# A change to a kernel

A Trainium2 kernel in Tile. Each change is traced through the code before it is run; then its result is given, and at the end why.

## The inputs

From the reference program:

~~~python
D_MODEL = 1024
BATCH = 1
SEQ = 512
DEPTH = 2
N_MIXERS = 3
BLOCK = 128
ROPE_THETA = 500000.0
ROPE_FRAC = 4
EPS = 1e-6
NEG_INF = -1e30
A_HEADS = 8
A_QK_DIM = 128
A_ROPE_DIM = A_QK_DIM // ROPE_FRAC
A_NOPE_DIM = A_QK_DIM - A_ROPE_DIM
A_V_DIM = 128
A_KV_RANK = 256
IDX_HEADS = 16
IDX_DIM = 64
TOPK_MAX = 256
B_HEADS = 16
B_KV_HEADS = 4
B_HEAD_DIM = 64
B_WINDOW = 128
C_HEADS = 8
C_HEAD_DIM = 128
C_BRANCHES = ((128, 1), (512, 4), (2048, 16))
MEM_LEN = 256
MEM_HEADS = 4
MEM_HEAD_DIM = 64
MEM_WIDTH = MEM_HEADS * MEM_HEAD_DIM
D_FF = 2816
CONV_WIDTH = 3
MIX_WIDTH = 1024
OUT_IN = MIX_WIDTH + MEM_WIDTH
A_SPLITS = (A_HEADS * A_QK_DIM, A_KV_RANK, A_ROPE_DIM, IDX_HEADS * IDX_DIM, IDX_DIM, IDX_HEADS, MEM_WIDTH)
B_SPLITS = (B_HEADS * B_HEAD_DIM, B_KV_HEADS * B_HEAD_DIM, B_KV_HEADS * B_HEAD_DIM, MEM_WIDTH)
C_SPLITS = (C_HEADS * C_HEAD_DIM, C_HEADS * C_HEAD_DIM, C_HEADS * C_HEAD_DIM, MEM_WIDTH)
N_A = len(range(0, DEPTH, N_MIXERS))
EXPAND = 2
def setup_inputs(seed=0):
    out = dict(first_inputs(seed))
    for name, value in second_inputs(seed + 1).items():
        if name != "x":
            out[name + "_2"] = value
    return out
def setup_inputs(seed=0):
    import zlib
    import numpy as np
    out = dict(_drawn_inputs(seed))
    spreads = {}
    factors = {'g_mem': 8.0,
     'a_kv_norm': 6.797,
     'b_sinks': 5.94,
     'f_conv_b': 2.875,
     'a_norm_2': 5.295,
     'kv_norm_2': 64.0,
     'cmp_pos_k_2': 58.858,
     'cmp_pos_v_2': 30.176,
     'b_norm_2': 64.0,
     'final_norm_2': 29.799,
     'g_ffn': 3.87}
    for name, (base, spread) in spreads.items():
        noise = np.random.default_rng([zlib.crc32(name.encode()), seed]).standard_normal(out[name].shape)
        drawn = base * np.exp(spread * noise) if base else spread * noise
        out[name] = __import__('jax').numpy.asarray(drawn.astype(out[name].dtype))
    for name, factor in factors.items():
        out[name] = (out[name] * factor).astype(out[name].dtype)
    return out
~~~

## The kernel

This version passes the check below. Parts that the changes do not touch are left out, as marked.

~~~python
from contextlib import ExitStack, contextmanager
import numpy as np
import concourse.bass as bass
import concourse.tile as tile
from concourse import mybir
from concourse._compat import with_exitstack
F32 = mybir.dt.float32
FR = mybir.dt.float32r
I32 = mybir.dt.int32
AF = mybir.ActivationFunctionType
ALU = mybir.AluOpType
AX = mybir.AxisListType
PSUM = bass.MemoryType.PSUM
S = 512
D = 1024
EPS = 1e-6
NEG = -1e30
FILL = -1e37
TAKEN = -3e38
THETA = 500000.0
SWAP8 = list(range(8, 16)) + list(range(0, 8)) + list(range(16, 32))
SWAP16 = list(range(16, 32)) + list(range(0, 16))
_COLS = {}
_n = 0
for _name, _w in (
    ("g_mix0", 8), ("g_mix1", 8), ("g_ffn0", 8), ("g_ffn1", 8), ("g_mem", 8), ("g_final", 8),
    ("a_norm", 8), ("kv_norm", 8), ("b_norm", 8), ("final_norm", 8), ("a_kv_norm", 2),
    ("fcw0", 66), ("fcw1", 66), ("fcb0", 22), ("fcb1", 22), ("scw", 48), ("sinks", 16),
    ("pos_k", 16), ("pos_v", 16), ("inv", 1), ("sgn", 1),
):
    _COLS[_name] = (_n, _w)
    _n += _w
NPAR = _n
ROW_OFF = [0, 128, 384, 768]
PT_OFF = [0, 512, 1024, 896]
WAIT = object()
LOADED = object()
class Queue:
    def __init__(self, kern):
        self.kern = kern
        self.tasks = []
    def add(self, gen, name=None):
        self.tasks.append([gen, name, 0])
    def advance(self, task):
        r = next(task[0])
        if r is LOADED:
            task[2] = 1
            return self.advance(task)
        task[2] += 1
        return r
    def ahead(self):
        if len(self.tasks) > 1 and self.tasks[0][2] > 3 and not self.tasks[1][2] and self.kern.wlive < 2:
            self.tasks[1][2] = 1
            r = next(self.tasks[1][0])
            assert r is LOADED or r is WAIT
    def step(self):
        for n, task in enumerate(self.tasks[:2]):
            try:
                if self.advance(task) is not WAIT:
                    self.ahead()
                    return True
            except StopIteration:
                self.tasks.pop(n)
                return True
        return False
    def fill(self, n):
        while n > 0 and self.tasks and self.step():
            n -= 1
    def until(self, name):
        n = 0
        while any(t[1] == name for t in self.tasks):
            n = 0 if self.step() else n + 1
            assert n < 100
    def drain(self):
        n = 0
        while self.tasks:
            n = 0 if self.step() else n + 1
            assert n < 100
def run(gen):
    for _ in gen:
        pass
def pipeline(heads, skew, queue, fill):
    n = len(heads)
    for i in range(-skew, n):
        if i + skew < n:
            heads[i + skew].scores()
        if i >= 0:
            heads[i].transpose()
        queue.fill(fill)
        if i >= 0:
            heads[i].values()
class Head:
    def __init__(self, scores, transpose, values):
        self.scores, self.transpose, self.values = scores, transpose, values
class Kern:
    def __init__(self, ctx, tc, d, out, npg=58):
        self.tc, self.nc, self.d, self.out = tc, tc.nc, d, out
        pool = lambda name, bufs, **kw: ctx.enter_context(tc.tile_pool(name=name, bufs=bufs, **kw))
        self.const = pool("const", 1)
        self.pgp = pool("pg", npg)
        self.wrp = pool("wr", 3)
        self.whp = pool("wh", 2)
        self.wlp = pool("wl", 2)
        self.smp = pool("sm", 24)
        self.ps_mm = pool("ps_mm", 2, space=PSUM)
        self.ps_s = pool("ps_s", 2, space=PSUM)
        self.ps_t = pool("ps_t", 2, space=PSUM)
        self.ps_o = pool("ps_o", 2, space=PSUM)
        self.wn = 0
        self.wlive = 0
        self.lo_dve = 0
        self.setup()
    @contextmanager
    def attention(self):
        with ExitStack() as es:
            for name, bufs in (("row", 3), ("pth", 2), ("ptl", 2), ("nsa", 1)):
                setattr(self, name + "p", es.enter_context(self.tc.tile_pool(name=name, bufs=bufs)))
            yield
    @contextmanager
    def more_pages(self, n):
        with self.tc.tile_pool(name="yp", bufs=n) as self.yp:
            self.yfree = n
            yield
    def ysplit(self, src):
        hl = []
        for _ in range(2):
            hl.append(self.yp.tile([128, S], FR, tag="y", name="y") if self.yfree else self.page(FR))
            self.yfree = max(0, self.yfree - 1)
        self.split(src, *hl)
        return hl
    def page(self, dt=F32):
        return self.pgp.tile([128, S], dt, tag="pg", name="pg")
    def sm(self, n, dt=F32):
        t = self.smp.tile([128, 16], dt, tag="sm", name="sm")
        return t[:, 0:n]
    def mmt(self):
        return self.ps_mm.tile([128, S], F32, tag="mm", name="mm")
    def st(self):
        return self.ps_s.tile([128, S], F32, tag="s", name="s")
    def tt(self):
        return self.ps_t.tile([128, S], F32, tag="t", name="t")
    def ot(self):
        return self.ps_o.tile([128, S], F32, tag="o", name="o")
    def col(self, name, i=0, n=1):
        c0, w = _COLS[name]
        return self.par[:, c0 + i:c0 + i + n]
    def split(self, src, hi, lo, he="A", le="V"):
        nc = self.nc
        if he == "A":
            nc.scalar.copy(out=hi, in_=src)
        else:
            nc.vector.tensor_copy(out=hi, in_=src)
        e = nc.vector if le == "V" else nc.gpsimd
        e.tensor_tensor(out=lo, in0=src, in1=hi.bitcast(F32), op=ALU.subtract)
    def mul(self, out, a, b, e="V"):
        (self.nc.vector if e == "V" else self.nc.gpsimd).tensor_tensor(out=out, in0=a, in1=b, op=ALU.mult)
    def add(self, out, a, b, e="V"):
        (self.nc.vector if e == "V" else self.nc.gpsimd).tensor_tensor(out=out, in0=a, in1=b, op=ALU.add)
    def mm(self, out, lhsT, rhs, start, stop):
        self.nc.tensor.matmul(out=out, lhsT=lhsT, rhs=rhs, start=start, stop=stop)
    def mm3(self, out, lh, ll, rh, rl, start, stop):
        self.mm(out, lh, rh, start, False)
        self.mm(out, lh, rl, False, False)
        self.mm(out, ll, rh, False, stop)
    def wload(self, dram, c0, cn):
        nc = self.nc
        raw = self.wrp.tile([128, 1024], F32, tag="wr", name="wr")
        nc.sync.dma_start(out=raw[:, 0:cn], in_=dram[:, c0:c0 + cn])
        hi = self.whp.tile([128, 1024], FR, tag="wh", name="wh")
        lo = self.wlp.tile([128, 1024], FR, tag="wl", name="wl")
        self.wn += 1
        dve = self.lo_dve and self.wn % self.lo_dve == 0
        self.split(raw[:, 0:cn], hi[:, 0:cn], lo[:, 0:cn], "A", "V" if dve else "P")
        return hi, lo
    def proj(self, *args, **kw):
        run(self.proj_g(*args, **kw))
    def proj_g(self, ps, dram, rhs, M=128, chunk=8, K=None):
        K = K or len(rhs)
        n = -(-K // chunk)
        per = -(-K // n)
        for c0 in range(0, K, per):
            cn = min(per, K - c0)
            wh, wl = self.wload(dram, c0 * M, cn * M)
            self.wlive += 1
            yield LOADED
            for k in range(cn):
                while c0 + k >= len(rhs):
                    yield WAIT
                rh, rl = rhs[c0 + k]
                sl = slice(k * M, (k + 1) * M)
                self.mm3(ps, wh[:, sl], wl[:, sl], rh, rl, c0 + k == 0, c0 + k == K - 1)
                if k == cn - 1:
                    self.wlive -= 1
                yield
    def setup(self):
        nc, const = self.nc, self.const
        self.par = const.tile([128, NPAR], F32, name="par")
        nc.sync.dma_start(out=self.par, in_=self.d["par"])
        self.ident = const.tile([128, 128], F32, name="ident")
        nc.gpsimd.memset(self.ident, 1.0)
        nc.gpsimd.affine_select(out=self.ident, in_=self.ident, pattern=[[1, 128]], compare_op=ALU.is_equal,
                                fill=0.0, base=0, channel_multiplier=-1)
        self.ones = const.tile([128, 128], F32, name="ones")
        nc.vector.memset(self.ones, 1.0)
        self.mhalf = const.tile([128, 4], F32, name="mhalf")
        nc.vector.memset(self.mhalf, -0.5)
        self.cmask = const.tile([128, S], F32, name="cmask")
        nc.gpsimd.memset(self.cmask, 0.0)
        nc.gpsimd.affine_select(out=self.cmask[:, 384:512], in_=self.cmask[:, 384:512], pattern=[[-1, 128]],
                                compare_op=ALU.is_ge, fill=NEG, base=0, channel_multiplier=1)
        self.bmask = const.tile([128, 256], F32, name="bmask")
        nc.gpsimd.memset(self.bmask, 0.0)
        nc.gpsimd.affine_select(out=self.bmask, in_=self.bmask, pattern=[[-1, 256]],
                                compare_op=ALU.is_ge, fill=NEG, base=128, channel_multiplier=1)
        nc.gpsimd.affine_select(out=self.bmask, in_=self.bmask, pattern=[[1, 256]],
                                compare_op=ALU.is_ge, fill=NEG, base=-1, channel_multiplier=-1)
        self.kmask = const.tile([128, 4, 32], F32, name="kmask")
        nc.gpsimd.memset(self.kmask, 0.0)
        nc.gpsimd.affine_select(out=self.kmask, in_=self.kmask, pattern=[[128, 4], [-16, 32]],
                                compare_op=ALU.is_ge, fill=NEG, base=-31, channel_multiplier=1)
    def rope_tables(self, posf):
        nc = self.nc
        twopi = 2.0 * np.pi
        c1 = 6.28125
        c2 = float(np.round((twopi - c1) * 2 ** 19) / 2 ** 19)
        c3 = float(np.float32(twopi - c1 - c2))
        magic = 12582912.0
        pi = float(np.nextafter(np.float32(np.pi), np.float32(0)))
        ang = self.page()
        nc.vector.tensor_scalar(out=ang, in0=posf, scalar1=self.col("inv"), scalar2=None, op0=ALU.mult)
        both = []
        for shift in (0.25, 0.0):
            k = self.page()
            nc.vector.tensor_scalar(out=k, in0=ang, scalar1=float(np.float32(1 / twopi)), scalar2=shift,
                                    op0=ALU.mult, op1=ALU.add)
            nc.vector.tensor_scalar(out=k, in0=k, scalar1=magic, scalar2=None, op0=ALU.add)
            nc.vector.tensor_scalar(out=k, in0=k, scalar1=-magic, scalar2=None, op0=ALU.add)
            r = self.page()
            for n, c in enumerate((c1, c2, c3)):
                nc.vector.scalar_tensor_tensor(out=r, in0=k, scalar=-c, in1=r if n else ang, op0=ALU.mult, op1=ALU.add)
            if shift:
                nc.vector.tensor_scalar(out=r, in0=r, scalar1=float(np.float32(np.pi / 2)), scalar2=None, op0=ALU.add)
            nc.vector.tensor_scalar(out=r, in0=r, scalar1=pi, scalar2=-pi, op0=ALU.min, op1=ALU.max)
            nc.scalar.activation(out=r, in_=r, func=AF.Sin)
            both.append(r)
        nc.vector.tensor_scalar(out=both[1], in0=both[1], scalar1=self.col("sgn"), scalar2=None, op0=ALU.mult)
        t16, t32 = [], []
        for n, src in enumerate(both):
            p = self.page()
            nc.scalar.copy(out=p[0:64], in_=src[0:64])
            nc.scalar.copy(out=p[64:128], in_=src[0:64])
            t16.append(p)
            p = self.page()
            nc.vector.memset(p[0:96], 1.0 - n)
            nc.scalar.copy(out=p[96:128], in_=src[96:128])
            t32.append(p)
        return t16, t32, both
    def sq_add(self, acc, src, g=None, last=False):
        nc = self.nc
        sq = self.page()
        kw = {} if g is None else {"scale": g}
        nc.scalar.activation(out=sq, in_=src, func=AF.Square, **kw)
        if acc is None:
            return sq
        self.add(acc, acc, sq, "V" if last else "P")
        return acc
    def ms_col(self, acc, nblk, scale, eps=EPS):
        nc = self.nc
        ps = self.st()
        accs = acc if isinstance(acc, list) else [acc]
        for i in range(nblk):
            for n, a in enumerate(accs):
                self.mm(ps[:, 2 * i:2 * i + 2], a[:, 128 * i:128 * i + 128], self.ones[:, 0:2], n == 0, n == len(accs) - 1)
        ms = self.sm(nblk)
        nc.vector.tensor_scalar(out=ms, in0=ps[:, 0:2 * nblk].rearrange("p (i two) -> p i two", two=2)[:, :, 0],
                                scalar1=scale, scalar2=eps, op0=ALU.mult, op1=ALU.add)
        return ms
    def rsqrt(self, ms):
        n = ms.shape[-1]
        rc = self.sm(n)
        self.nc.gpsimd.tensor_tensor(out=rc, in0=ms, in1=self.mhalf[:, 0:n], op=ALU.pow)
        return rc
    def bcast(self, rc):
        nc = self.nc
        n = rc.shape[-1]
        dg = self.page()
        dv = dg[:, 0:128 * n].rearrange("p (i t) -> p i t", i=n)
        self.mul(dv, self.ident[:, None, :].to_broadcast([128, n, 128]), rc.unsqueeze(2).to_broadcast([128, n, 128]))
        ps = self.st()
        self.mm(ps[:, 0:128 * n], self.ones, dg[:, 0:128 * n], True, True)
        rb = self.page()
        nc.scalar.copy(out=rb[:, 0:128 * n], in_=ps[:, 0:128 * n])
        return rb
    def stats(self, acc, nblk=4, scale=1.0 / D):
        rc = self.rsqrt(self.ms_col(acc, nblk, scale))
        return rc, self.bcast(rc)
    def stats_g(self, acc, n1, n2, nblk, scale, done):
        for _ in range(n1):
            yield WAIT
        rc = self.rsqrt(self.ms_col(acc, nblk, scale))
        for _ in range(n2):
            yield WAIT
        done(rc, self.bcast(rc))
    def gsplit(self, x, gname, k):
        nc = self.nc
        g = self.col(gname, k) if isinstance(gname, str) else gname[:, k:k + 1]
        hi, lo = self.page(FR), self.page(FR)
        nc.scalar.activation(out=hi, in_=x, func=AF.Copy, scale=g)
        nc.vector.scalar_tensor_tensor(out=lo, in0=x, scalar=g, in1=hi.bitcast(F32), op0=ALU.mult, op1=ALU.subtract)
        return hi, lo
    def scaled(self, cs, rb, e="V"):
        r = []
        for t in cs:
            p = self.page()
            self.mul(p, t, rb, e)
            r.append(p)
        return r
    def rope(self, ps, cs, masks=(SWAP8,)):
        nc = self.nc
        C, Sn = cs
        sh = self.page()
        n = 128 // len(masks)
        for i, m in enumerate(masks):
            nc.vector.stream_shuffle(out=sh[i * n:(i + 1) * n], in_=ps[i * n:(i + 1) * n], mask=m)
        q = self.page()
        self.mul(q, ps, C)
        self.mul(sh, sh, Sn)
        self.add(q, q, sh)
        return q
    def stack2(self, q, le="V"):
        nc = self.nc
        s0, s1 = self.page(FR), self.page(FR)
        e = nc.vector if le == "V" else nc.gpsimd
        nc.scalar.copy(out=s0[0:64], in_=q[0:64])
        nc.scalar.copy(out=s1[64:128], in_=q[64:128])
        e.tensor_tensor(out=s0[64:128], in0=q[0:64], in1=s0[0:64].bitcast(F32), op=ALU.subtract)
        e.tensor_tensor(out=s1[0:64], in0=q[64:128], in1=s1[64:128].bitcast(F32), op=ALU.subtract)
        return s0, s1
    def rep_split(self, k, r0, hi, lo):
        nc = self.nc
        src = k[r0:r0 + 64]
        o = 64 - r0
        nc.scalar.copy(out=hi[r0:r0 + 64], in_=src)
        nc.scalar.copy(out=hi[o:o + 64], in_=src)
        for b in (r0, o):
            nc.vector.tensor_tensor(out=lo[b:b + 64], in0=src, in1=hi[r0:r0 + 64].bitcast(F32), op=ALU.subtract)
    def score64(self, ps, qs, blk, kh, kl):
        t = slice(128 * blk, 128 * blk + 128)
        self.mm(ps, qs[:, t], kh, True, False)
        self.mm(ps, qs[:, t], kl, False, True)
    def normalise(self, row, r4, segs, e):
        nc = self.nc
        for i, (o, n) in enumerate(segs):
            r = r4[:, i:i + 1]
            if e == "P":
                self.mul(row[:, o:o + n], row[:, o:o + n], r.to_broadcast([128, n]), "P")
            else:
                nc.vector.tensor_scalar(out=row[:, o:o + n], in0=row[:, o:o + n], scalar1=r, scalar2=None, op0=ALU.mult)
    def transpose_rows(self, row, banks):
        nc = self.nc
        th = self.pthp.tile([128, 1280], FR, tag="pth", name="pth")
        tl = self.ptlp.tile([128, 1280], FR, tag="ptl", name="ptl")
        at = 0
        for blocks in banks:
            ps = self.tt()
            for b, o in enumerate(blocks):
                nc.tensor.transpose(out=ps[:, 128 * b:128 * b + 128], in_=row[:, o:o + 128], identity=self.ident)
            n = 128 * len(blocks)
            self.split(ps[:, 0:n], th[:, at:at + n], tl[:, at:at + n])
            at += n
        return th, tl
    CAUSAL_BANKS = [[ROW_OFF[i] for i in range(4)],
                    [ROW_OFF[i] + 128 for i in range(1, 4)] + [ROW_OFF[3] + 384],
                    [ROW_OFF[i] + 256 for i in range(2, 4)]]
    def causal_head(self, score, masks, scale, values, gate=None):
        nc = self.nc
        st = {}
        def scores():
            row = st["row"] = self.rowp.tile([128, 1280], F32, tag="row", name="row")
# ... lines 380 to 395 left out
            nc.vector.reciprocal(out=r4, in_=r4)
            if gate is not None:
                self.mul(r4, r4, gate)
            self.normalise(row, r4, [(ROW_OFF[i], 128 * (i + 1)) for i in range(4)], "P")
        def transpose():
            st["t"] = self.transpose_rows(st["row"], self.CAUSAL_BANKS)
        return Head(scores, transpose, lambda: values(*st["t"]))
    def pv64(self, o, blocks, start, stop):
        n = len(blocks)
        for b, (v, ph, pl, c, w) in enumerate(blocks):
            self.mm(o[:, c:c + w], v, ph, start and b == 0, False)
            self.mm(o[:, c:c + w], v, pl, False, stop and b == n - 1)
    def causal_blocks(self, vs, th, tl):
        return [(vs[j], th[:, PT_OFF[j]:PT_OFF[j] + 512 - 128 * j], tl[:, PT_OFF[j]:PT_OFF[j] + 512 - 128 * j],
                 128 * j, 512 - 128 * j) for j in range(4)]
    def o_add(self, dst, o):
        tmp = self.page()
        self.nc.scalar.copy(out=tmp[0:64], in_=o[64:128])
        self.add(dst, o[0:64], tmp[0:64])
    def fsplit(self, src, le="V"):
        hi, lo = self.page(FR), self.page(FR)
        self.split(src, hi, lo, "A", le)
        return hi, lo
    def mem_load(self):
        self.mem_raw = []
        for kk in range(4):
            p = self.page()
            self.nc.sync.dma_start(out=p.rearrange("p (a t) -> p a t", a=2),
                                   in_=self.d["memT"].rearrange("(k p) t -> p k t", p=128)[:, 2 * kk:2 * kk + 2, :])
            self.mem_raw.append(p)
    def mem_norm(self):
# ... lines 427 to 432 left out
        for kk in range(4):
            hi, lo = self.page(FR), self.page(FR)
            for a in range(2):
                sl = slice(256 * a, 256 * a + 256)
                g = self.col("g_mem", 2 * kk + a)
                nc.scalar.activation(out=hi[:, sl], in_=raw[kk][:, sl], func=AF.Copy, scale=g)
                nc.vector.scalar_tensor_tensor(out=lo[:, sl], in0=raw[kk][:, sl], scalar=g, in1=hi[:, sl].bitcast(F32),
                                               op0=ALU.mult, op1=ALU.subtract)
                hl.append((hi[:, sl], lo[:, sl]))
        self.mem_hl = hl
        def done(rc, rb):
            self.mem_rc, self.mem_rb = rc, rb
        yield from self.stats_g(acc, 4, 6, 2, 1.0 / D, done)
    def mem_kv(self, layer, done):
        nc = self.nc
        kh = [self.page(FR), self.page(FR)]
        kl = [self.page(FR), self.page(FR)]
        for t in range(2):
            ps = self.mmt()
            yield from self.proj_g(ps[:, 0:256], self.d["w_mem_k"][layer, t], self.mem_hl)
            km = self.page()
            self.mul(km[:, 0:256], ps[:, 0:256], self.mem_rb[:, 0:256])
            for a in range(2):
                sl = slice(256 * a, 256 * a + 256)
                self.rep_split(km[:, 0:256], 64 * a, kh[t][:, sl], kl[t][:, sl])
        vs = [self.page(FR) for _ in range(2)]
        chunks = [self.wload(self.d["w_mem_v"][layer], 1024 * c, 1024) for c in range(2)]
        self.wlive += 2
        yield LOADED
        for b in range(2):
            ps = self.mmt()
            t = slice(128 * b, 128 * b + 128)
            for kk in range(8):
                wh, wl = chunks[kk // 4]
                xh, xl = self.mem_hl[kk]
                w = slice(256 * (kk % 4), 256 * (kk % 4) + 256)
                self.mm3(ps[:, 0:256], xh[:, t], xl[:, t], wh[:, w], wl[:, w], kk == 0, kk == 7)
                if kk == 7:
                    self.wlive -= 1
                yield
            v = vs[b].rearrange("p (h two d) -> p h two d", h=4, two=2)
            src = ps[:, 0:256].rearrange("p (h d) -> p h d", h=4)
            rc = self.mem_rc[:, b:b + 1]
            nc.scalar.activation(out=v[:, :, 0, :], in_=src, func=AF.Copy, scale=rc)
            nc.vector.scalar_tensor_tensor(out=v[:, :, 1, :], in0=src, scalar=rc, in1=v[:, :, 0, :].bitcast(F32),
                                           op0=ALU.mult, op1=ALU.subtract)
        done(kh, kl, vs)
    def mem_heads(self, qm, kv, out):
# ... lines 481 to 484 left out
        def head(h):
            t, a = divmod(h, 2)
            sl = slice(256 * a, 256 * a + 256)
            st = {}
            def scores():
                row = st["row"] = self.rowp.tile([128, 1280], F32, tag="row", name="row")
                m4, l4, nm, r4 = self.sm(4), self.sm(4), self.sm(4), self.sm(4)
                for b in range(2):
                    ps = self.st()
                    for c in range(2):
                        self.score64(ps[:, 256 * c:256 * c + 256], qm[t][a], 2 * b + c, kh[t][:, sl], kl[t][:, sl])
                    nc.vector.tensor_reduce(out=m4[:, 2 * b:2 * b + 2], in_=ps.rearrange("p (a k) -> p a k", a=2),
                                            axis=AX.X, op=ALU.max)
# ... lines 498 to 505 left out
            def transpose():
                st["t"] = self.transpose_rows(st["row"], [[256 * i + 128 * j for i in range(4)] for j in range(2)])
            def values():
                th, tl = st["t"]
                o = self.ot()
                self.pv64(o, [(vs[j].rearrange("p (h d) -> p h d", h=4)[:, h, :], th[:, 512 * j:512 * j + 512],
                               tl[:, 512 * j:512 * j + 512], 0, 512) for j in range(2)], True, True)
                if a == 0:
                    ops[t] = self.page()
                self.o_add(ops[t][64 * a:64 * a + 64], o)
                if a == 1:
                    out.append(self.fsplit(ops[t]))
            return Head(scores, transpose, values)
        return [head(h) for h in range(4)]
    def out_proj(self, queue, dram, rhs, K, x, gname=None, g2=None):
        r = {"x": [], "hl": [], "acc": None, "acc2": None}
        def task(m):
            xm = x(m)
            ps = self.mmt()
            yield from self.proj_g(ps, dram[m], rhs, K=K)
            xn = self.page()
            self.add(xn, ps, xm)
            r["x"].append(xn)
            if gname is not None:
                r["hl"].append(self.gsplit(xn, gname, m))
            r["acc"] = self.sq_add(r["acc"], xn, last=m == 7)
            if g2:
                r["acc2"] = self.sq_add(r["acc2"], xn, self.col(g2, m), last=m == 7)
# ... lines 534 to 536 left out
    def mixer_a(self, x, g, pos, put, out_g):
# ... lines 538 to 541 left out
        def first_task(t, bank):
            ps = pst[t] = bank()
            yield from self.proj_g(ps, w[t], hl, K=8)
        banks = [self.mmt, self.tt, self.ot, self.tt, self.ot, self.mmt, self.tt, self.ot, self.mmt]
        queue = Queue(self)
# ... lines 547 to 569 left out
        cs32 = self.scaled(tabs[1], rb, "P")
        put("t16", tabs[0])
        run(first[3])
        for t in range(3, 8):
# ... lines 574 to 581 left out
        widx = self.const.tile([128, 4, 16], F32, name="widx")
# ... lines 583 to 599 left out
        def rotate(t):
            if t < 8:
                qr[t] = self.rope(pst[t], cs16)
        def stack(t):
            if t < 8:
                qi[t] = self.stack2(qr[t])
        left = [0]
        def rounds(n):
            for _ in range(min(n, left[0])):
                for i in range(1, 4):
                    m8 = self.sm(8)
                    a = accs[i][:, 0:128 * (i + 1)]
                    nc.vector.max(out=m8, in_=a)
                    nc.vector.match_replace(out=a, in_to_replace=m8, in_values=a, imm_value=TAKEN)
                left[0] -= 1
                if not left[0]:
                    for i in range(1, 4):
                        a = accs[i][:, 0:128 * (i + 1)]
                        nc.vector.tensor_scalar(out=a, in0=a, scalar1=TAKEN, scalar2=NEG, op0=ALU.not_equal, op1=ALU.mult)
        craw, cacc, kvm, chl = [], [], [], []
        def c_task(t):
            ps = self.mmt()
            for n, p in enumerate(self.proj_g(ps, w[17 + t], hl)):
                if n == 4:
                    rounds(1)
                yield p
            c = self.page()
            self.mul(c, ps, rb)
            craw.append(c)
            cacc.append(self.sq_add(None, c))
        def c_norm(rc, crb):
            for t in range(2):
                cn = self.page()
                nc.vector.scalar_tensor_tensor(out=cn, in0=craw[t], scalar=self.col("a_kv_norm", t), in1=crb, op0=ALU.mult, op1=ALU.mult)
                chl.append(self.fsplit(cn))
        qm, qa, kk, vh = [], {}, {}, {}
        def qm_task(t):
            ps = self.mmt()
            yield from self.proj_g(ps, w[19 + t], hl)
            rounds(1)
            q = self.page()
            self.mul(q, ps, rb)
            qm.append(self.stack2(q))
        def q_task(t):
            ps = self.mmt()
            for n, p in enumerate(self.proj_g(ps, w[9 + t], hl)):
                if n == 4:
                    rounds(1)
                yield p
            rounds(1)
            qa[t] = self.fsplit(self.rope(ps, cs32, (SWAP16,)), "P")
        def v_task(hg):
            wh, wl = self.wload(d["a_w_uv"], 1024 * hg, 1024)
            self.wlive += 1
            yield LOADED
            for b in range(4):
                ps = self.mmt()
                t = slice(128 * b, 128 * b + 128)
                for k in range(2):
                    c = slice(512 * k, 512 * k + 512)
                    self.mm3(ps, chl[k][0][:, t], chl[k][1][:, t], wh[:, c], wl[:, c], k == 0, k == 1)
                    yield
                vh[hg, b] = self.fsplit(ps)
            self.wlive -= 1
        def k_task(hg):
            ukh, ukl = self.wload(d["a_w_uk"], 768 * hg, 768)
            self.wlive += 1
            yield LOADED
            for hh in range(4):
                h = 4 * hg + hh
                ps = self.mmt()
                for k in range(2):
                    c = slice((2 * hh + k) * 96, (2 * hh + k) * 96 + 96)
                    self.mm3(ps[0:96], ukh[:, c], ukl[:, c], chl[k][0], chl[k][1], k == 0, k == 1)
                    yield
                kh, kl = self.page(FR), self.page(FR)
                self.split(ps[0:96], kh[0:96], kl[0:96])
                nc.sync.dma_start(out=kh[96:128].bitcast(F32), in_=krh[96:128].bitcast(F32))
                nc.sync.dma_start(out=kl[96:128].bitcast(F32), in_=krl[96:128].bitcast(F32))
                kk[h] = kh, kl
            self.wlive -= 1
        for t in range(2):
            queue.add(c_task(t), "c")
        queue.add(self.mem_norm())
        queue.add(self.stats_g(cacc, 2, 4, 4, 1.0 / 256, c_norm), "c")
        for t in range(2):
            queue.add(qm_task(t), "qm")
        queue.add(self.mem_kv(0, lambda *a: kvm.extend(a)), "kv")
        for t in range(8):
            queue.add(q_task(t), "q")
        for hg in range(2):
            queue.add(v_task(hg), "v")
        queue.add(self.mem_kv(1, lambda *a: put("kv1", [p for part in a for p in part])), "kv1")
        queue.until(3)
        rotate(1)
        stack(0)
        stack(1)
        for t in range(8):
            indexer(2 * t)
            rotate(t + 2)
            if t < 4:
                queue.until(t + 4)
            else:
                queue.fill(8)
            indexer(2 * t + 1)
            stack(t + 2)
        for i in range(1, 4):
            sl = accs[i][:, 128 * i:128 * i + 128]
            nc.gpsimd.affine_select(out=sl, in_=sl, pattern=[[-1, 128]], compare_op=ALU.is_ge, fill=FILL, base=0,
                                    channel_multiplier=1)
        left[0] = 16
        masks = [self.cmask[:, 384:512]] + [accs[i][:, 0:128 * (i + 1)] for i in range(1, 4)]
        rhs = []
        def head(h):
            hg, hh = divmod(h, 4)
            def score(sp, i, n):
                while h not in kk:
                    assert queue.step()
                t = slice(128 * i, 128 * i + 128)
                qh, ql = qa[h]
                kh, kl = kk[h]
                self.mm(sp, qh[:, t], kh[:, 0:n], True, False)
                self.mm(sp, qh[:, t], kl[:, 0:n], False, False)
                self.mm(sp, ql[:, t], kh[:, 0:n], False, True)
            def values(th, tl):
                o = self.ot()
                c = slice(128 * hh, 128 * hh + 128)
                for j in range(4):
                    q = slice(PT_OFF[j], PT_OFF[j] + 512 - 128 * j)
                    v = vh[hg, j]
                    self.mm3(o[:, 128 * j:512], v[0][:, c], v[1][:, c], th[:, q], tl[:, q], j == 0, j == 3)
                rhs.append(self.fsplit(o))
            return self.causal_head(score, masks, scale, values)
        queue.until("kv")
        queue.fill(8)
        pipeline(self.mem_heads(qm, kvm, rhs), 2, queue, 8)
        for hg in range(2):
            queue.add(k_task(hg), "k")
        queue.until("v")
        res = self.out_proj(queue, d["a_w_out"], rhs, 10, x, out_g)
        queue.fill(6)
        pipeline([head(h) for h in range(8)], 2, queue, 3)
        queue.drain()
        return res
    def mixer_b(self, x, hl, rc, rb, cs16, kv1, out_g):
        nc, d = self.nc, self.d
        scale = 64 ** -0.5
        w = d["b_w_in"]
        cs16 = self.scaled(cs16, rb)
        kh, kl = [], []
        for t in range(2):
            ps = self.mmt()
            self.proj(ps, w[8 + t], hl)
            k = self.rope(ps, cs16)
            for a in range(2):
                h, l = self.page(FR), self.page(FR)
                self.rep_split(k, 64 * a, h, l)
                kh.append(h)
                kl.append(l)
        vs = self.nat_v(d["b_w_v"], hl, rc, 4)
        queue = Queue(self)
        qm, qb, rhs = [], {}, []
        def qm_task(t):
            ps = self.mmt()
            yield from self.proj_g(ps, w[10 + t], hl)
            q = self.page()
            self.mul(q, ps, rb)
            qm.append(self.stack2(q))
        def q_task(t):
            ps = self.mmt()
            yield from self.proj_g(ps, w[t], hl)
            qb[t] = self.stack2(self.rope(ps, cs16), "P")
        ops = {}
        def head(h):
# ... lines 774 to 779 left out
            def scores():
                while t not in qb:
                    assert queue.step()
                row = st["row"] = self.rowp.tile([128, 1280], F32, tag="row", name="row")
# ... lines 784 to 801 left out
            def transpose():
                blk = lambda j, i: off[i] + (0 if i == 0 else 128 * (j - i + 1))
                st["t"] = self.transpose_rows(st["row"], [[blk(0, 0), blk(0, 1), blk(2, 2), blk(2, 3)],
                                                          [blk(1, 1), blk(1, 2), blk(3, 3)]])
            def values():
                th, tl = st["t"]
                o = self.ot()
                v = lambda j: vs[j].rearrange("p (g d) -> p g d", g=4)[:, g, :]
                self.pv64(o, [(v(j), th[:, at:at + n], tl[:, at:at + n], 128 * j, n)
                              for j, at, n in ((0, 0, 256), (2, 256, 256), (1, 512, 256), (3, 768, 128))], True, True)
                if a == 0:
                    ops[t] = self.page()
                self.o_add(ops[t][64 * a:64 * a + 64], o)
                if a == 1:
                    rhs.append(self.fsplit(ops[t]))
# ... lines 817 to 823 left out
        res = self.out_proj(queue, d["b_w_out"], rhs, 10, x, out_g)
        pipeline(self.mem_heads(qm, kv1, rhs) + [head(h) for h in range(16)], 2, queue, 4)
        queue.drain()
        return res
    def nat_v(self, dram, hl, rc, ng):
        nc = self.nc
        N = 64 * ng
        per = 1024 // N
        outs = []
        chunks = [self.wload(dram, 1024 * c, 1024) for c in range(8 // per)]
        for b in range(4):
            ps = self.mmt()
            t = slice(128 * b, 128 * b + 128)
            for k in range(8):
                wh, wl = chunks[k // per]
                c = slice(N * (k % per), N * (k % per) + N)
                self.mm3(ps[:, 0:N], hl[k][0][:, t], hl[k][1][:, t], wh[:, c], wl[:, c], k == 0, k == 7)
            vp = self.page(FR)
            v = vp.rearrange("p (g two d) -> p g two d", g=ng, two=2)
# ... lines 843 to 849 left out
    def conv3(self, dst, src, w, e="V"):
        nc = self.nc
        nc.vector.scalar_tensor_tensor(out=dst[:, 1:S], in0=src[:, 0:S - 1], scalar=w(1), in1=dst[:, 1:S], op0=ALU.mult, op1=ALU.add)
        nc.vector.scalar_tensor_tensor(out=dst[:, 2:S], in0=src[:, 0:S - 2], scalar=w(0), in1=dst[:, 2:S], op0=ALU.mult, op1=ALU.add)
    def ffn(self, layer, x, hl, rb, out_g, g2=None):
# ... lines 855 to 857 left out
        for j in range(22):
# ... lines 859 to 862 left out
            t = self.page()
            cw = lambda i: self.col(f"fcw{layer}", 22 * i + j)
            nc.vector.tensor_scalar(out=t, in0=a, scalar1=cw(2), scalar2=self.col(f"fcb{layer}", j), op0=ALU.mult, op1=ALU.add)
            self.conv3(t, a, cw)
# ... lines 867 to 872 left out
        queue = Queue(self)
# ... lines 874 to 876 left out
    def short_conv(self, x, hl, rb, rb2, out_g):
# ... lines 878 to 880 left out
        for j in range(16):
# ... lines 882 to 888 left out
            t = self.page()
            cw = lambda i: self.col("scw", 16 * i + j)
            nc.vector.tensor_scalar(out=t, in0=c, scalar1=cw(2), scalar2=None, op0=ALU.mult)
            self.conv3(t, c, cw)
# ... lines 893 to 903 left out
        queue = Queue(self)
# ... lines 905 to 907 left out
    def compress(self, name, tiles, hl, rb):
        nc, d = self.nc, self.d
        r = [self.cmpp.tile([128, 2, 544], F32, tag="cr", name="cr") for _ in range(2)]
        for t in range(2):
# ... lines 912 to 914 left out
            for a in range(2):
                p = slice(64 * a, 64 * a + 64)
                self.mul(r[t][0:64, a, 0:512], ps[p], rb[p])
                self.mul(r[t][64:128, a, 0:511], ps[p, 1:512], rb[p, 1:512])
# ... lines 919 to 930 left out
        for m in range(2):
            ps = self.mmt()
            for c in range(2):
                wh, wl = self.wload(d["cmp_w1_" + name][m], 1024 * c, 1024)
                for k in range(8):
                    a = 8 * c + k
                    bh, bl = blk[a // 4]
                    cs = slice(128 * (a % 4), 128 * (a % 4) + 128)
                    self.mm3(ps[:, 0:128], wh[:, 128 * k:128 * k + 128], wl[:, 128 * k:128 * k + 128], bh[:, cs], bl[:, cs], a == 0, a == 15)
            hg = self.page()
            nc.scalar.activation(out=hg[:, 0:128], in_=ps[:, 0:128], func=AF.Gelu_apprx_tanh)
            hid.append(hg)
        return hid
    def nsa(self, x_at, hl, hb, rc, rb, cs16, out_g):
# ... lines 945 to 947 left out
        kch = self.nsap.tile([128, 4, 64], FR, name="kch")
        kcl = self.nsap.tile([128, 4, 64], FR, name="kcl")
        for t in (kch, kcl):
            nc.vector.memset(t.bitcast(F32), 0.0)
        with self.tc.tile_pool(name="cmp", bufs=2) as self.cmpp:
            hid = self.compress("k", 0, hl, rb)
            wh, wl = self.wload(d["cmp_w2_k"], 0, 256)
            ps = self.mmt()
            for m in range(2):
                hh, hlo = self.page(FR), self.page(FR)
                self.split(hid[m][:, 0:128], hh[:, 0:128], hlo[:, 0:128])
                c = slice(128 * m, 128 * m + 128)
                self.mm3(ps[:, 0:128], wh[:, c], wl[:, c], hh[:, 0:128], hlo[:, 0:128], m == 0, m == 1)
            for a in range(2):
                p = slice(64 * a, 64 * a + 64)
                src = ps[p, 0:128].rearrange("p (g n) -> p g n", g=4)
                self.split(src, kch[p, :, 32 * a:32 * a + 32], kcl[p, :, 32 * a:32 * a + 32])
            vc = self.nsap.tile([64, 2, 4, 128], FR, name="vc")
            nc.vector.memset(vc.bitcast(F32), 0.0)
            hid = self.compress("v", 2, hl, rb)
            wh, wl = self.wload(d["cmp_w2_v"], 0, 128)
            hr = []
            for m in range(2):
                hh, hlo = self.page(FR), self.page(FR)
                src = hid[m][:, 0:128].rearrange("p (g n) -> p g n", g=4).unsqueeze(2).to_broadcast([128, 4, 2, 32])
                o4 = lambda t: t[:, 0:256].rearrange("p (g r n) -> p g r n", g=4, r=2)
                self.nc.vector.tensor_copy(out=o4(hh), in_=src)
                self.nc.vector.tensor_tensor(out=o4(hlo), in0=src, in1=o4(hh.bitcast(F32)), op=ALU.subtract)
                hr.append((hh, hlo))
            ps = self.mmt()
            for g in range(4):
                for m in range(2):
                    c = slice(64 * g, 64 * g + 64)
                    self.mm3(ps[0:64, 64 * g:64 * g + 64], hr[m][0][:, c], hr[m][1][:, c], wh[:, 64 * m:64 * m + 64],
                             wl[:, 64 * m:64 * m + 64], m == 0, m == 1)
            for a in range(2):
                p = slice(32 * a, 32 * a + 32)
                self.split(ps[p, 0:256].rearrange("p (g d) -> p g d", g=4), vc[p, a, :, 0:64], vc[p, a, :, 64:128])
        with self.more_pages(3):
# ... lines 987 to 1012 left out
            gate = self.nsap.tile([128, 48, 4], F32, name="gate")
# ... lines 1014 to 1019 left out
            def q_task(t):
                ps = self.mmt()
                yield from self.proj_g(ps, w[t], hl)
                qf = self.page()
                self.mul(qf, ps, rb)
                u = self.fsplit(qf, "P")
                sh = self.page()
                nc.vector.stream_shuffle(out=sh, in_=qf, mask=SWAP8)
                self.mul(sh, sh, cs16[1])
                qr = self.page()
                self.mul(qr, qf, cs16[0])
                self.add(qr, qr, sh)
                qs[t] = u, self.stack2(qr)
            def z_task(t):
                ps = self.mmt()
                yield from self.proj_g(ps, w[8 + t], hl)
                z = self.page()
                self.mul(z, ps, rb)
                th = self.page()
                nc.scalar.activation(out=th, in_=z, func=AF.Tanh, scale=0.5)
                nc.vector.scalar_tensor_tensor(out=z, in0=th, scalar=1.0, in1=z, op0=ALU.add, op1=ALU.mult)
                zs[t] = z
            def cmp_pair(t):
                g = t // 2
                st = {}
                def scores():
                    while t not in qs:
                        assert queue.step()
                    uh, ul = qs[t][0]
                    sp = self.st()
                    for i in range(4):
                        ti = slice(128 * i, 128 * i + 128)
                        self.mm3(sp[:, 64 * i:64 * i + 64], uh[:, ti], ul[:, ti], kch[:, g, :], kcl[:, g, :], True, True)
                    e = st["e"] = self.rowp.tile([128, 1280], F32, tag="row", name="row")
                    ev = e[:, 0:256].rearrange("p (i a n) -> p i a n", i=4, a=2)
# ... lines 1055 to 1068 left out
                def transpose():
                    e = st["e"]
                    tp = self.tt()
                    for i in range(4):
                        nc.tensor.transpose(out=tp[0:64, 128 * i:128 * i + 128], in_=e[:, 64 * i:64 * i + 64], identity=self.ident)
                    ch, cl = self.page(FR), self.page(FR)
                    self.split(tp[0:64], ch[0:64], cl[0:64])
                    os_[t] = ch, cl
                return Head(scores, transpose, lambda: None)
            def branch(h, br):
                t, a = divmod(h, 2)
                g = t // 2
                kh, kl = ks[br]
                def score(sps, i, n):
                    self.score64(sps, qs[t][1][a], i, kh[g][:, 0:n], kl[g][:, 0:n])
                def values(th, tl):
# ... lines 1085 to 1092 left out
                    if br == 1:
# ... lines 1094 to 1097 left out
                        if a == 1:
                            while t not in zs:
                                assert queue.step()
                            self.mul(op, op, zs[t])
# ... lines 1102 to 1117 left out
def model(ctx, tc, d, out, upto=None):
    nc = tc.nc
    K = Kern(ctx, tc, d, out)
    dram = ctx.enter_context(tc.tile_pool(name="dram", bufs=1, space=bass.MemoryType.DRAM))
    got = {}
    def put(name, pages):
        t = dram.tile([128, len(pages), S], F32, name=name)
        for n, p in enumerate(pages):
            nc.sync.dma_start(out=t[:, n], in_=p.bitcast(F32))
        def get(n, dt=F32):
            p = K.page(dt)
            nc.sync.dma_start(out=p.bitcast(F32), in_=t[:, n])
            return p
        got[name] = get
        return get
    three = lambda r: (r["x"], r["hl"], r["acc"])
    def dump(x):
        for m in range(8):
            nc.sync.dma_start(out=out[128 * m:128 * m + 128], in_=x[m])
    def x_in(m):
        p = K.page()
        nc.sync.dma_start(out=p, in_=d["xT"][128 * m:128 * m + 128])
        return p
    with K.attention():
        pos = K.page(I32)
        nc.sync.dma_start(out=pos, in_=d["positions"].to_broadcast([128, S]))
        x, hl, acc = three(K.mixer_a(x_in, "g_mix0", pos, put, "g_ffn0"))
        kv1, t16 = got["kv1"], got["t16"]
    if upto == 1:
        return dump(x)
    rc, rb = K.stats(acc)
    x = put("x0", x)
    with K.more_pages(22):
        x, hl, acc = three(K.ffn(0, x, hl, rb, "g_mix1"))
    if upto == 2:
        return dump(x)
    rc, rb = K.stats(acc)
    x = put("x1", x)
    with K.attention():
        kv1 = [kv1(n, FR) for n in range(6)]
        x, hl, acc = three(K.mixer_b(x, hl, rc, rb, [t16(0), t16(1)], (kv1[0:2], kv1[2:4], kv1[4:6]), "g_ffn1"))
    if upto == 3:
        return dump(x)
    rc, rb = K.stats(acc)
    x = put("x2", x)
    gfa = K.const.tile([128, 8], F32, name="gfa")
    K.mul(gfa, K.col("g_final", 0, 8), K.col("a_norm", 0, 8))
# ... lines 1165 to 1183 left out
    if upto == 4:
        return dump(x1)
    x = put("x3", x1)
    with K.more_pages(22):
        x, hl, acc = three(K.short_conv(x, hl, rb, rb2, "kv_norm"))
    if upto == 5:
        return dump(x)
    rc, rb = K.stats(acc)
    back = put("x4", x)
    with K.attention():
        cs = [K.page(), K.page()]
        for n in range(2):
            nc.sync.dma_start(out=cs[n], in_=d["rope2"][n])
        x, _, acc = three(K.nsa(back, hl, lambda: [K.gsplit(x[m], "b_norm", m) for m in range(8)], rc, rb, cs, None))
    if upto == 6:
        return dump(x)
# ... lines 1200 to 1208 left out
def _stat(w, m=128):
    k, n = w.shape
    t = -(-n // m)
    if t * m != n:
        w = np.concatenate([w, np.zeros((k, t * m - n), w.dtype)], axis=1)
    return np.ascontiguousarray(w.reshape(k // 128, 128, t, m).transpose(2, 1, 0, 3).reshape(t, 128, (k // 128) * m))
def _mov(w):
    k, n = w.shape
    return np.ascontiguousarray(w.reshape(k // 128, 128, n).transpose(1, 0, 2).reshape(128, (k // 128) * n))
def _cols(v):
    return np.ascontiguousarray(np.asarray(v).reshape(-1, 128).T)
def _inv(rot):
    return THETA ** (-np.arange(0, rot, 2, dtype=np.float32) / np.float32(rot)).astype(np.float32)
def _arrays(i):
# ... lines 1223 to 1228 left out
    par = np.zeros((128, NPAR), f)
    def put(name, a):
        c, w = _COLS[name]
        assert a.shape == (128, w), (name, a.shape)
        par[:, c:c + w] = a
    for l in range(2):
        put(f"g_mix{l}", _cols(i["g_mix"][l]))
        put(f"g_ffn{l}", _cols(i["g_ffn"][l]))
        put(f"fcw{l}", _cols(i["f_conv_w"][l].reshape(-1)))
        put(f"fcb{l}", _cols(i["f_conv_b"][l]))
    put("g_mem", _cols(i["g_mem"]))
    put("g_final", _cols(i["g_final"]))
    put("a_norm", _cols(i["a_norm_2"][0]))
    put("kv_norm", _cols(i["kv_norm_2"]))
    put("b_norm", _cols(i["b_norm_2"][0]))
    put("final_norm", _cols(i["final_norm_2"]))
    put("a_kv_norm", _cols(i["a_kv_norm"][0]))
    put("scw", _cols(i["a_conv_w_2"][0].reshape(-1)))
    put("sinks", np.broadcast_to(i["b_sinks"][0][None, :], (128, 16)))
    put("pos_k", _cols(i["cmp_pos_k_2"].reshape(-1)))
    put("pos_v", _cols(i["cmp_pos_v_2"].reshape(-1)))
    inv16, inv32 = _inv(16), _inv(32)
    p = np.zeros((128, 1), f)
    p[0:16, 0] = np.tile(inv16, 2)
    p[96:128, 0] = np.tile(inv32, 2)
    put("inv", p)
    p = np.zeros((128, 1), f)
    p[0:8], p[8:16], p[96:112], p[112:128] = -1, 1, -1, 1
    put("sgn", p)
    d["par"] = par
    ang = np.arange(S, dtype=f)[None, :] * inv16[:, None]
# ... lines 1260 to 1275 left out
    d["a_w_uv"] = np.ascontiguousarray(uv.reshape(128, 2 * 2 * 512))
    back = lambda o: np.concatenate([o[1024:], o[:1024]], axis=0)
    d["a_w_out"] = _stat(back(i["a_w_out"][0]))
    w = i["b_w_in"][0]
# ... lines 1280 to 1302 left out
def kernel(**inputs):
    import concourse.bacc as _bacc
    from concourse.bass_utils import run_bass_kernel_spmd as _run
    nc = _bacc.Bacc("TRN2", target_bir_lowering=False, num_devices=1)
    arrays = {f"in_{k}": v for k, v in _arrays(inputs).items()}
    d = {k[3:]: nc.dram_tensor(k, v.shape, mybir.dt.from_np(v.dtype), kind="ExternalInput").ap() for k, v in arrays.items()}
    out = nc.dram_tensor("out_0_dram", (D, S), F32, kind="ExternalOutput").ap()
    with tile.TileContext(nc) as tc:
        model(tc, d, out)
    r = _run(nc, [arrays], core_ids=[0])
    return np.ascontiguousarray(r.results[0]["out_0_dram"].T)[None]
~~~

## The check

Each version is built for the chip and then run in the instruction-level simulator with its race detector on. The run must end, and the outputs must be finite and agree with the reference within bounds. A version can fail by a data race, a semaphore race, a deadlock, NaN or inf, wrong values, a read of memory that it has not written, or a refusal by the build. The simulator fills memory that was never written with NaN and refuses most reads of bytes that still belong to an earlier tile. Tile gives a tile its slot at its first write; tiles of one tag take their slots in the order in which the code first writes them, while other ready work may be reordered; a deadlock over slots is found when the kernel is built. The race detector takes semaphore waits and drains, with what follows from them, as order. Queue order serves between TensorE's matmuls and transposes, except in the row-tile case below; on another engine it does not order a compute instruction's write after an earlier compute instruction's read, whatever the distance. It also counts as data races, when nothing orders them, two engines on one PSUM bank and 32-partition quadrant, reads included; two matmuls from different row tiles of one tiling mode into one bank and quadrant; and two Pool instructions in which different Q7 cores both read or both write the same 16 partitions, the cores being counted from each operand's start partition. A wait on an engine's compute instruction covers its earlier compute instructions. Most reads of SBUF or PSUM bytes last written under another tensor's name are refused, padding included.

## Change 1, to the kernel above

~~~diff
--- before.py
+++ after.py
@@ -49,7 +49,7 @@
         task[2] += 1
         return r
     def ahead(self):
-        if len(self.tasks) > 1 and self.tasks[0][2] > 3 and not self.tasks[1][2] and self.kern.wlive < 2:
+        if len(self.tasks) > 1 and self.tasks[0][2] > 3 and not self.tasks[1][2] and self.kern.wlive < self.kern.wmax:
             self.tasks[1][2] = 1
             r = next(self.tasks[1][0])
             assert r is LOADED or r is WAIT
@@ -93,21 +93,21 @@
     def __init__(self, scores, transpose, values):
         self.scores, self.transpose, self.values = scores, transpose, values
 class Kern:
-    def __init__(self, ctx, tc, d, out, npg=58):
+    def __init__(self, ctx, tc, d, out, npg=54):
         self.tc, self.nc, self.d, self.out = tc, tc.nc, d, out
         pool = lambda name, bufs, **kw: ctx.enter_context(tc.tile_pool(name=name, bufs=bufs, **kw))
         self.const = pool("const", 1)
         self.pgp = pool("pg", npg)
         self.wrp = pool("wr", 3)
-        self.whp = pool("wh", 2)
-        self.wlp = pool("wl", 2)
+        self.whp = pool("wh", 3)
+        self.wlp = pool("wl", 3)
         self.smp = pool("sm", 24)
         self.ps_mm = pool("ps_mm", 2, space=PSUM)
         self.ps_s = pool("ps_s", 2, space=PSUM)
         self.ps_t = pool("ps_t", 2, space=PSUM)
         self.ps_o = pool("ps_o", 2, space=PSUM)
         self.wn = 0
-        self.wlive = 0
+        self.wlive, self.wmax = 0, 3
         self.lo_dve = 0
         self.setup()
     @contextmanager
@@ -178,20 +178,27 @@
         K = K or len(rhs)
         n = -(-K // chunk)
         per = -(-K // n)
-        for c0 in range(0, K, per):
-            cn = min(per, K - c0)
-            wh, wl = self.wload(dram, c0 * M, cn * M)
+        ws = []
+        def load():
+            c0 = per * len(ws)
+            ws.append(self.wload(dram, c0 * M, (min(K, c0 + per) - c0) * M))
             self.wlive += 1
-            yield LOADED
-            for k in range(cn):
-                while c0 + k >= len(rhs):
-                    yield WAIT
-                rh, rl = rhs[c0 + k]
-                sl = slice(k * M, (k + 1) * M)
-                self.mm3(ps, wh[:, sl], wl[:, sl], rh, rl, c0 + k == 0, c0 + k == K - 1)
-                if k == cn - 1:
-                    self.wlive -= 1
-                yield
+        for k in range(K):
+            if k // per == len(ws):
+                load()
+                if k == 0:
+                    yield LOADED
+            while k >= len(rhs):
+                yield WAIT
+            wh, wl = ws[k // per]
+            rh, rl = rhs[k]
+            sl = slice((k % per) * M, (k % per + 1) * M)
+            self.mm3(ps, wh[:, sl], wl[:, sl], rh, rl, k == 0, k == K - 1)
+            if k % per == 2 and len(ws) < n and self.wlive < self.wmax:
+                load()
+            if k % per == per - 1 or k == K - 1:
+                self.wlive -= 1
+            yield
     def setup(self):
         nc, const = self.nc, self.const
         self.par = const.tile([128, NPAR], F32, name="par")
@@ -685,11 +692,11 @@
         for t in range(2):
             queue.add(qm_task(t), "qm")
         queue.add(self.mem_kv(0, lambda *a: kvm.extend(a)), "kv")
+        queue.add(self.mem_kv(1, lambda *a: put("kv1", [p for part in a for p in part])), "kv1")
         for t in range(8):
             queue.add(q_task(t), "q")
         for hg in range(2):
             queue.add(v_task(hg), "v")
-        queue.add(self.mem_kv(1, lambda *a: put("kv1", [p for part in a for p in part])), "kv1")
         queue.until(3)
         rotate(1)
         stack(0)
~~~

### Trace

1. The diff, hunk by hunk.
 - `Queue.ahead`: the bound on `wlive` goes from 2 to `wmax`.
 - `Kern.__init__`: `npg` goes from 58 to 54, tags `wh` and `wl` from 2 to 3 slots, and `wmax` is 3. `wr` stays at 3.
 - `proj_g`: chunk loads move into `load()`. A later chunk may load after the third block of the current one. `LOADED` is yielded only for the first chunk.
 - `mixer_a`: the `kv1` task moves from behind `v` to directly behind `kv`.

2. Space. A page is 512 x 4 = 2048 bytes per partition, so four fewer give back 8192. One `wh` tile and one `wl` tile are 1024 x 4 = 4096 bytes each, so one more of both costs 8192. The total is unchanged, in every region where `more_pages` or `attention` opens pools on top.

3. Does `proj_g` still multiply the right blocks? Take K=8: n=1, per=8. k=0 gives 0 == len(ws), so it loads 8*M columns; slices run from 0 to 8M; start holds at k=0 and stop at k=7.
 Take K=10: n=2, per=5. Chunk 0 covers k=0..4 and chunk 1 starts at column 5*M with 5*M columns; k=7 uses `ws[1]` and slice 2.
 Take K=22: n=3, per=8. The third load has c0=16 and length 22-16=6; k=21 uses slice 5 of `ws[2]`.
 `len(ws) < n` keeps the prefetch from loading past the end. The index, start and stop expressions agree with the old ones.

4. Does `wlive` balance? Each `load` adds one. The subtraction fires at k%per == per-1 or k == K-1. For K=22 that is k=7, 15, 21: three of each. For K=10 it is k=4, 9. Both conditions at once subtract once only.

5. Does the generator protocol survive? `ahead` asserts that the first `next` gives `LOADED` or `WAIT`. The new code yields `LOADED` after the first load, before any matmul. `c_task` and `q_task` test `n == 4`; with K=8 the sequence is LOADED and then eight yields, as before. The protocol holds.

6. Can more than three weight tiles be live, with the blocked one needed first? Run the K=22 output projection. m0: k=2 loads chunk 1, wlive 2; the count is then 4, and `ahead` loads m1 chunk 0, wlive 3. k=7 gives 2; k=10 loads chunk 2, wlive 3; k=15 gives 2; k=21 gives 1. m1 repeats it. The maximum is three.
 With K=10 and only four operands in `rhs`, m0 has chunks 0 and 1 and m1 has chunk 0: three. m1 reaches k=2 with wlive 3 and does not prefetch. m0 finishes k=4 first, giving 2; m1 finishes k=4, giving 1, and its unconditional load at k=5 gives 2. An unconditional later load always follows the release of the same task's earlier chunk.

7. `mem_kv` loads two tiles without a check. Its K half leaves none of its own live. The task behind it can hold one, because `ahead` touches only `tasks[1]` and only once, and `mem_kv` never yields WAIT. So 1+2 = 3 tiles in three slots. With the new order the follower of `kv` is `kv1`, whose own prefetch is one tile, and the follower of `kv1` is `q_task(0)`, also one. `nat_v` with ng=4 holds 8/4 = 2 chunks. No cycle appears in `wh` or `wl`.

8. `wr` keeps three slots. A raw tile is released after the ACT copy and the subtract that follow its DMA, with no matmul traced in between.

9. Does moving `kv1` break an order in the code? `kv1` reads `mem_hl`, `mem_rb` and `mem_rc`, which `kv` needs as well, so they exist by then. `put("kv1", ...)` writes a DRAM tile that is fetched only after `mixer_a`. `until("kv")` still covers both `qm` tasks. `until("v")` still covers all `q` tasks, so `qa` and `vh` exist before the heads.

10. Are sixteen `rounds` still reached? `left[0] = 16` is set after the indexer loop. Eight `q_task`s call `rounds(1)` twice each: sixteen. Moving `kv1` in front of them only postpones them, and `until("v")` precedes the causal heads. The masks are complete before their first read.

11. Do 54 pages deadlock in `mixer_a`? The old tight point was `kv1` behind `v`: three mask pages (taking one per `accs[i]`), two for `krh` and `krl`, four memory-head outputs, eight `mem_hl`, one `mem_rb`, four `chl`, sixteen `qa`, sixteen `vh`: 54. Adding `kh`, `kl` and `vs[0]`, less `mem_rb`, gives 58, exactly the old pool.
 In the new place `kv1` meets `hl` 16, masks 3, `cs32` 2, `krh`/`krl` 2, `qm` 4, `kvm` 6, `mem_hl` 8, `mem_rb` 1, `chl` 4: 46. Its own four key pages and `vs[0]`, less `mem_rb`, give 50. Memory-head temporaries bring this to about 53. Then `mem_hl` goes before `qa` and `vh` fill. After `v`: 3+2+4+4+16+16 = 45, and the `kk` lead of about four heads stays below 54. The move is what makes the smaller pool fit.

12. The other regions. `ffn` has 54+22 = 76: `rhs` 44, `x` 8, `hl` 16 and a few temporaries make about 72. The end of `mixer_a` holds `rhs` 20, `x` 8, `hl` 16 and temporaries, about 49. `mixer_b` counts to about 51.
 `nsa` has 54+3 = 57. Its `ks`, `vs` and queue order are in left-out lines, so its peak cannot be formed. A rough count (16 inputs, about 24 keys and values, tables, a few per head pair) comes close to the pool; this stays open.

13. New neighbours. The extra loads use the same SP DMA, ACT copy and Pool subtract as before. The Trainium skill's SBUF page says that TensorE only reads SBUF, and Tile makes each matmul wait for its chunk. The prefetch adds no PSUM tile, so bank use is unchanged. No race follows.

14. Weighing. The loop rewrite, weight slots, round count and `mixer_a` pages close. The riskiest access is the first write of a page in a pool four smaller; in `mixer_a` it closes through `kv1` running in front of `q`, while `nsa` leaves a possible slot deadlock. The forecast is a pass, with deadlock the main alternative.

Verdict before the run: it passes the check (chance of passing: 64 in 100).

### Result

The version passed the check.

## Why change 1 passed

A near version deadlocked:

~~~text
DeadlockException: Deadlock detected!
Tile pg_2197 (needed by I-2198, InstTensorTensor from kernel.py::156) is waiting for a slot of tag 'pg' (without tag= or offset=, a tile's tag is its name) of pool 'pg' (bufs=54); all of that tag's slots are held by pg_1111, pg_1112, pg_1117, pg_1118, pg_1138, pg_1467, pg_1468, pg_1554, pg_1555, pg_1657, pg_1658, pg_1769, pg_1770, pg_1809, pg_1810, pg_1856, pg_1857, pg_1940, pg_1941, pg_1958, pg_1959, pg_2014, pg_2015, pg_2054, pg_2055, pg_2065, pg_2066, pg_2082, pg_2083, pg_2093, pg_2094, pg_2104, pg_2105, pg_2115, pg_2116, pg_2137, pg_2138, pg_2148, pg_2149, pg_2159, pg_2160, pg_421, pg_422, [cut]
[cut]
~~~

From that version to this one:

~~~diff
--- before.py
+++ after.py
@@ -693,9 +693,9 @@
             queue.add(qm_task(t), "qm")
         queue.add(self.mem_kv(0, lambda *a: kvm.extend(a)), "kv")
+        queue.add(self.mem_kv(1, lambda *a: put("kv1", [p for part in a for p in part])), "kv1")
         for t in range(8):
             queue.add(q_task(t), "q")
         for hg in range(2):
             queue.add(v_task(hg), "v")
-        queue.add(self.mem_kv(1, lambda *a: put("kv1", [p for part in a for p in part])), "kv1")
         queue.until(3)
         rotate(1)
~~~

The easiest place to break was the `pg` tag, cut from 58 slots to 54. What keeps it right is `queue.add(self.mem_kv(1, ...), "kv1")` standing directly behind `kv`.

The near version differs only in placing that line behind the `v` tasks. By then these pages wait for later reads: 3 masks, `krh` and `krl` 2, memory-head outputs 4, `mem_hl` 8, `mem_rb` 1, `chl` 4, `qa` 16, `vh` 16, which is 54. The next page is `km`, first written by `self.mul(km[:, 0:256], ...)`. The message fits: an InstTensorTensor needs pg_2197 and all 54 slots are held. The message gives an id and line 156, which is the body of `mul`; that fits `km`, though the message does not give the variable's name. `mem_hl` and `mem_rb` are released only by `kv1` itself, and the heads need `k_task`, queued behind it.

In the passing order `kv1` runs before `qa` and `vh` are written. Pages in use come to 46, and its keys and `vs[0]`, less `mem_rb`, make 50. `mem_hl` is then free before the 32 pages fill. The deciding rule, from the check text and the message, is that a first write needs a free slot and a slot cycle is refused at build. The old kernel kept the late order with 58 slots, exactly its peak.

On a chip. No chip run of this version is shown, and a pass in the simulator leaves that open.

The trace in hindsight. Step 11 decided it: it recounted the late order to 54 held and 58 at the peak, and the early order to 50, and named the move as what makes the smaller pool fit. Step 12 rested on left-out lines for `ffn`, `mixer_b` and `nsa`, and "about 53" and "about four heads" in step 11 were estimates. The pass settles the open doubt about `nsa`: its page demand fits 57 slots. It also settles that three `wh` and three `wl` slots build without a cycle.

To carry over. When a shared tile pool is made smaller, count the live tiles at each queued task's first write in the new task order; a task that holds the last readers of old tiles can run earlier to free them before later tasks fill the pool.
